# A change to a kernel

A Trainium2 kernel in Tile. Each change is traced through the code before it is run; then its result is given, and at the end why.

## The inputs

From the reference program:

~~~python
D_MODEL = 1024
BATCH = 1
SEQ = 512
DEPTH = 2
MIX_WIDTH = D_MODEL // 2
N_BRANCH = 3
NORM_EPS = 1e-6
SGU_GROUPS = 4
SGU_CHUNK = 128
SGU_WIDTH = MIX_WIDTH
SGU_GROUP_DIM = SGU_WIDTH // SGU_GROUPS
SWA_HEADS = 8
SWA_KV_HEADS = 2
SWA_HEAD_DIM = MIX_WIDTH // SWA_HEADS
SWA_GROUP = SWA_HEADS // SWA_KV_HEADS
WINDOW = 128
ROPE_THETA = 500000.0
ROPE_DIM = SWA_HEAD_DIM // 4
DN_HEADS = 4
DN_HEAD_DIM = MIX_WIDTH // DN_HEADS
DN_CONV = 4
DN_CHUNK = 64
D_FF = ((8 * D_MODEL // 3 + 255) // 256) * 256
IN_WIDTHS = (SGU_WIDTH, SGU_WIDTH,
             SWA_HEADS * SWA_HEAD_DIM, SWA_KV_HEADS * SWA_HEAD_DIM, SWA_KV_HEADS * SWA_HEAD_DIM,
             3 * MIX_WIDTH, MIX_WIDTH, DN_HEADS, DN_HEADS,
             N_BRANCH * D_MODEL)
IN_COLS = sum(IN_WIDTHS)
kernel_name = 'hybrid_gated_parallel_mixers'
_first_inputs = setup_inputs
~~~

The reference program's inputs, by name, type and shape:

~~~text
x: float32 [1, 512, 1024]
positions: int32 [1, 512]
attn_norm: float32 [2, 1024]
w_in: float32 [2, 1024, 6920]
sgu_ln_g: float32 [2, 512]
sgu_ln_b: float32 [2, 512]
sgu_w: float32 [2, 4, 128, 128]
sgu_b: float32 [2, 4, 128]
attn_sinks: float32 [2, 8]
dn_conv_w: float32 [2, 4, 1536]
dn_a_log: float32 [2, 4]
dn_dt_bias: float32 [2, 4]
dn_norm: float32 [2, 128]
w_branch: float32 [2, 3, 512, 1024]
w_out: float32 [2, 1024, 1024]
ffn_norm: float32 [2, 1024]
w_gate_up: float32 [2, 1024, 5632]
w_down: float32 [2, 2816, 1024]
final_norm: float32 [1024]
~~~

## The kernel

This version passes the check below. Parts that the changes do not touch are left out, as marked.

~~~python
import math
from contextlib import ExitStack
import numpy as np
import concourse.bass as bass
import concourse.tile as tile
from concourse import mybir
from concourse._compat import with_exitstack
F32 = mybir.dt.float32
F32R = mybir.dt.float32r
I32 = mybir.dt.int32
AF = mybir.ActivationFunctionType
ALU = mybir.AluOpType
PE = mybir.EngineType.PE
AX = mybir.AxisListType
P = 128
T = 512
NCH = T // P
D = 1024
KT = D // P
DEPTH = 2
FF = 2816
KF = FF // P
EPS = 1e-6
HEAD_PERM = [0, 4, 1, 5, 2, 6, 3, 7]
# ... lines 25 to 34 stand in the diff
@with_exitstack
def hybrid_kernel(ctx, tc, x0, pos, wi, wkv, wb, wo, wg, wd, gn, convw, lng, lnb, sguw, sgub,
                  sinks, alog, dtb, dnn, out, depth=DEPTH, dbg=None):
    nc = tc.nc
    PSUM = bass.MemoryType.PSUM
    dbg = dbg or {}
    const = ctx.enter_context(tc.tile_pool(name="const", bufs=1))
    lay = ctx.enter_context(tc.tile_pool(name="lay", bufs=1))
    base = ctx.enter_context(tc.tile_pool(name="base", bufs=1))
# ... lines 44 to 64 stand in the diff
    nc.gpsimd.memset(ones, 1.0)
    def tri(name, pattern, base_, cm, cmp):
        t = cst([P, P], name)
        nc.gpsimd.affine_select(t, ones, pattern=pattern, compare_op=cmp, fill=0.0, base=base_,
                                channel_multiplier=cm)
        return t
# ... lines 71 to 83 left out
    for b in LEVELS:
        t = cst([P, P], f"lm{b}")
        nc.gpsimd.tensor_tensor(t, blk[2 * b], blk[b], ALU.subtract)
# ... lines 87 to 101 left out
    def rope_tables():
        with tc.tile_pool(name="rope", bufs=1) as rp:
# ... lines 104 to 115 left out
            nc.vector.tensor_scalar(n, ang, 1.0 / (2 * math.pi), magic, ALU.mult, ALU.add)
            nc.vector.tensor_scalar(n, n, magic, None, ALU.subtract)
            nc.vector.tensor_scalar(nh, n, 1.0 / 4096, magic, ALU.mult, ALU.add)
            nc.vector.tensor_scalar(nh, nh, magic, 4096.0, ALU.subtract, ALU.mult)
            nc.vector.tensor_tensor(n, n, nh, ALU.subtract)
# ... lines 121 to 123 left out
            for c in (c1, c2, c3):
                for m in (nh, n):
                    nc.vector.scalar_tensor_tensor(ang, m, -c, ang, ALU.mult, ALU.add)
            lim = float(np.nextafter(np.float32(math.pi), np.float32(0)))
            nc.vector.tensor_scalar(ang, ang, lim, -lim, ALU.min, ALU.max)
            nc.scalar.activation(sinT, ang, AF.Sin)
            w = rp.tile([P, NCH, 8], F32, name="w")
            nc.vector.tensor_scalar(ang, ang, math.pi / 2, None, ALU.add)
            nc.vector.tensor_scalar(w, ang, math.pi, -2 * math.pi, ALU.is_gt, ALU.mult)
            nc.vector.tensor_tensor(ang, ang, w, ALU.add)
# ... lines 134 to 145 stand in the diff
        for i, (xh, xl) in enumerate(xs):
            sl = slice(off + i * P, off + (i + 1) * P)
            nc.tensor.matmul(ps, lhsT=wh[:, sl], rhs=xh, start=first and i == 0, stop=False)
            nc.tensor.matmul(ps, lhsT=wh[:, sl], rhs=xl, start=False, stop=False)
            nc.tensor.matmul(ps, lhsT=wl[:, sl], rhs=xh, start=False, stop=last and i == len(xs) - 1)
    def fm_tile(src, xs):
        ps = mm_bank()
        fm_acc(ps, wload(src), 0, xs, True, True)
        return ps
    def tm_group(srcs, width, xs):
        banks = [mm_bank() for _ in range(NCH)]
        for j, src in enumerate(srcs):
            wh, wl = wload(src, 2 * width)
            for c in range(NCH):
                tk = slice(c * P, (c + 1) * P)
                for kk in range(2):
                    xh, xl = xs[2 * j + kk]
# ... lines 163 to 168 left out
    gnt = cst([P, 2 * DEPTH + 1, KT], "gnt")
    nc.sync.dma_start(gnt, gn)
    def split_hl(k):
        return (base.tile([P, T], F32R, tag=f"hH{k}", name=nm("hH")),
                base.tile([P, T], F32R, tag=f"hL{k}", name=nm("hL")))
    class Norm:
        def __init__(self, gi, final=False):
            self.gi = gi
            self.final = final
            self.acc = rot("sqacc")
            self.xs = []
        def add(self, k, xt):
            g = gnt[:, self.gi, k:k + 1]
            if not self.final:
                xh, xl = split_hl(k)
                nc.scalar.activation(xh, xt, AF.Copy, scale=g)
                nc.vector.scalar_tensor_tensor(xl, xt, g, xh.bitcast(F32), ALU.mult, ALU.subtract)
                self.xs.append((xh, xl))
            if k == 0:
                nc.scalar.activation(self.acc, xt, AF.Square)
            else:
                sq = rot("sq")
# ... lines 191 to 197 stand in the diff
            ms = base.tile([P, NCH], F32, tag="ms", name=nm("ms"), bufs=2)
            nc.vector.tensor_scalar(ms, ps[:, :NCH], 1.0 / D, EPS, ALU.mult, ALU.add)
            self.rst = base.tile([P, NCH], F32, tag="rst", name=nm("rst"), bufs=2)
            nc.gpsimd.tensor_tensor(self.rst, ms, nhalf[:, :NCH], ALU.pow)
            dg = rot("dg")
# ... lines 203 to 209 stand in the diff
    xscr = dram.tile([KT, P, T], F32, name="xscr")
    def dump(name, ap):
        if name in dbg:
            nc.sync.dma_start(dbg[name], ap)
# ... lines 214 to 219 stand in the diff
            return t
        cw = lp([P, 12, 4], "cw", convw[l])
        snk = lp([P, 8], "snk", sinks[l])
        al = lp([P, 4], "al", alog[l])
        db = lp([P, 4], "db", dtb[l])
        dn = lp([P, P], "dn", dnn[l])
        wsT = lp([P, 4, P], "wsT", sguw[l])
        bsr = lp([P, 4, P], "bsr", sgub[l])
        nc.gpsimd.tensor_tensor(wsT, wsT, tri_le.unsqueeze(1).broadcast_to([P, 4, P]), ALU.mult)
        nsnk = lay.tile([P, 8], F32, tag="nsnk", name=nm("nsnk"))
        nc.vector.tensor_scalar(nsnk, snk, -1.0, None, ALU.mult)
        rst8 = lay.tile([P, NCH], F32, tag="rst8", name=nm("rst8"))
        nc.vector.tensor_scalar(rst8, rst, 0.125, None, ALU.mult)
# ... lines 233 to 243 stand in the diff
            nc.scalar.activation(vt[:, c, :], banks[c][:, 128:256], AF.Copy, scale=r)
            nc.vector.tensor_scalar(ba[:, c, :], banks[c][:, 256:264], r, None, ALU.mult)
        def small(name, n=16, bufs=1):
            return lay.tile([P, n], F32, tag=name, name=nm(name), bufs=bufs)
        def v44(t):
            return t.rearrange("p (c h) -> p c h", h=4)
        bet = small("bet")
        nc.vector.tensor_scalar(v44(bet), ba[:, :, 0:4], -1.0, 80.0, ALU.mult, ALU.min)
        nc.scalar.activation(bet, bet, AF.Exp)
        nc.vector.tensor_scalar(bet, bet, 1.0, None, ALU.add)
        nc.vector.reciprocal(bet, bet)
        sx = small("sx")
        nc.vector.tensor_tensor(v44(sx), ba[:, :, 4:8], db.unsqueeze(1).broadcast_to([P, NCH, 4]), ALU.add)
        se = small("se")
        nc.vector.scalar_tensor_tensor(se, sx, -1.0, sx, ALU.mult, ALU.min)
        nc.scalar.activation(se, se, AF.Exp)
        sz = small("sz")
        nc.vector.tensor_scalar(sz, se, 2.0, None, ALU.add)
# ... lines 262 to 267 left out
        for kk in (15, 13, 11, 9, 7, 5, 3):
            nc.vector.scalar_tensor_tensor(spl, spl, 1.0 / kk, sz2, ALU.add, ALU.mult)
        nc.vector.scalar_tensor_tensor(spl, spl, 1.0, sz, ALU.add, ALU.mult)
        nc.vector.tensor_scalar(sx, sx, 0.0, None, ALU.max)
        nc.vector.scalar_tensor_tensor(spl, spl, 2.0, sx, ALU.mult, ALU.add)
        ea = small("ea", 4)
        nc.scalar.activation(ea, al, AF.Exp)
# ... lines 275 to 298 stand in the diff
                    pre = rot("pre")
                    nc.vector.tensor_tensor(pre, ps, rep, ALU.mult)
                    cv = rot("cv")
                    nc.vector.tensor_scalar(cv, pre, cw[:, ti, 3:4], None, ALU.mult)
                    for i in (2, 1, 0):
                        n = 3 - i
                        nc.vector.scalar_tensor_tensor(cv[:, n:], pre[:, :T - n], cw[:, ti, i:i + 1], cv[:, n:],
                                                       ALU.mult, ALU.add)
                    nc.scalar.activation(pre, cv, AF.Tanh, scale=0.5)
                    nc.vector.scalar_tensor_tensor(dst, pre, 1.0, cv, ALU.add, ALU.mult)
                qk.append(t2)
                vv.append(tv)
            return qk, vv
        def dn_group(gi, qk, vv, wk):
            hs = [2 * gi, 2 * gi + 1]
            def wt(shape, name, bufs=1):
                return wk.tile(shape, F32, tag=name, name=nm(name), bufs=bufs)
            def h2(t):
                return t[:, :256].rearrange("p (h i) -> p h i", h=2)
            def bc(m):
                return m.unsqueeze(1).broadcast_to([P, 2, P])
            def colb(t, i):
                return t[:, i:i + 2].unsqueeze(2).broadcast_to([P, 2, P])
            blkscr = dram.tile([8, 16 * 1032], F32, name=nm("blkscr"), tag=f"blkscr{gi}")
            las, kns, fqs = [], [], []
# ... lines 324 to 331 stand in the diff
                    nc.tensor.transpose(pq[:, hl * P:(hl + 1) * P], qk[hl][1][:, tk], ident)
                ss = wt([P, 4], "ss", 4)
                jk = wt([P, P], "ojk", 2)
                for hl in range(2):
                    nc.scalar.activation(jk, pt[:, hl * P:(hl + 1) * P], AF.Square, accum_out=ss[:, hl:hl + 1])
                    nc.scalar.activation(jk, pq[:, hl * P:(hl + 1) * P], AF.Square, accum_out=ss[:, 2 + hl:3 + hl])
                nc.vector.tensor_scalar(ss, ss, 4 * EPS, None, ALU.add)
                nk = wt([P, 2], "nk", 2)
                nc.gpsimd.tensor_tensor(nk, ss[:, 0:2], half[:, :2], ALU.pow)
                sj = wt([P, 2], "sj", 2)
                nc.vector.reciprocal(sj, ss[:, 0:2])
                nc.vector.tensor_tensor(sj, sj, bet[:, col[0]:col[0] + 2], ALU.mult)
# ... lines 344 to 363 stand in the diff
                        nc.tensor.matmul(o[:, a, :], lhsT=qk[hl][0][:, tk], rhs=qk[hl][a][:, tk],
                                         start=True, stop=True)
                    nc.vector.scalar_tensor_tensor(la[:, hl], o, sj[:, hl:hl + 1], bc(dc[:, hl, :]),
                                                   ALU.mult, ALU.mult)
                las.append(la)
                nc.gpsimd.dma_start(blkscr[2 * c:2 * c + 2, :P * P].rearrange("h (j i) -> j h i", i=P), la[:, :, 0, :])
# ... lines 370 to 377 left out
            for i in range(1, 16):
# ... lines 379 to 381 left out
                nc.vector.tensor_reduce(tb[:, i, 0:i], v, axis=AX.X, op=ALU.add)
# ... lines 383 to 385 left out
            for t, n_ in ((tb, "t"), (ub, "u")):
                sc_ = dram.tile([64, 256], F32, name=nm("sc" + n_), tag=f"sc{n_}{gi}")
# ... lines 388 to 393 left out
            for c in range(NCH):
                tk = slice(c * P, (c + 1) * P)
                col = [4 * c + h for h in hs]
                la, kn = las[c], kns[c]
# ... lines 398 to 401 left out
                                                cc[:, 2 * c + hl, :].unsqueeze(1).broadcast_to([P, 8, 16]),
                                                blk[16].rearrange("p (n b) -> p n b", b=16), ALU.mult)
                    return t
                Tm = expand(tcol[0], "Tm")
                U = expand(tcol[1], "U")
# ... lines 407 to 419 stand in the diff
                                             start=True, stop=True)
                        nc.vector.tensor_tensor(Tm, Tm, h2(pz), ALU.subtract)
                        U = wt([P, 2, P], "U", 2)
                        for hl in range(2):
                            nc.vector.transpose(U[:, hl, :], Tm[:, hl, :])
                    else:
                        for hl in range(2):
                            nc.tensor.matmul(pz[:, hl * P:(hl + 1) * P], lhsT=ys[:, hl, :], rhs=U[:, hl, :],
                                             start=True, stop=True)
                            nc.tensor.matmul(pz[0:64, 256 + hl * 64:256 + (hl + 1) * 64], lhsT=U[0:64, hl, 0:64],
                                             rhs=ys[0:64, hl, 0:64], start=True, stop=True)
# ... lines 431 to 443 stand in the diff
                nc.vector.tensor_scalar(U[0:64, :, 64:128], pz[0:64, 0:128].rearrange("p (h i) -> p h i", h=2),
                                        -1.0, None, ALU.mult)
                if c == 0 and gi == 0:
# ... lines 447 to 453 stand in the diff
                                         start=True, stop=True)
                    for hl in range(2):
                        nc.vector.scalar_tensor_tensor(x_[:, hl, :], pk[:, hl * P:(hl + 1) * P],
                                                       negc[:, col[hl]:col[hl] + 1], kn[:, 1, hl, :],
# ... lines 458 to 464 stand in the diff
                y = wt([P, 2, P], "y", 1)
# ... lines 466 to 472 stand in the diff
                    Sn = wt([P, 2, P], "S", 2)
                    if c == 0:
                        nc.vector.tensor_copy(Sn, h2(pS))
                    else:
                        for hl in range(2):
                            nc.vector.scalar_tensor_tensor(Sn[:, hl, :], S[:, hl, :], ecd[:, col[hl]:col[hl] + 1],
                                                           pS[:, hl * P:(hl + 1) * P], ALU.mult, ALU.add)
# ... lines 480 to 491 stand in the diff
                if c > 0:
                    nc.vector.tensor_tensor(o_, h2(pa), o_, ALU.add)
                else:
                    nc.scalar.copy(o_, h2(pa))
                ms = wt([P, 2], "oms", 2)
# ... lines 497 to 501 left out
                nc.vector.scalar_tensor_tensor(f, fqs[c][:, 2:4], 4 * P * EPS, ms, ALU.mult, ALU.add)
                nc.gpsimd.tensor_tensor(f, f, nhalf[:, :2], ALU.pow)
                for hl in range(2):
                    zh = zg[c][:, hs[hl] * P:(hs[hl] + 1) * P]
                    nc.vector.scalar_tensor_tensor(zh, o_[:, hl, :], f[:, hl:hl + 1], zh, ALU.mult, ALU.mult)
        def gelu2(x):
            w = rot("gw")
            nc.scalar.activation(w, x, AF.Square)
# ... lines 510 to 535 stand in the diff
                nc.vector.bn_stats(st6, gv)
                mv = lay.tile([P, 2], F32, tag="mv", name=nm("mv"), bufs=2)
                nc.vector.bn_aggr(mv, st6)
                rs = lay.tile([P, 1], F32, tag="rs", name=nm("rs"), bufs=2)
                nc.vector.tensor_scalar(rs, mv[:, 1:2], 4 * EPS, None, ALU.add)
                nc.gpsimd.tensor_tensor(rs, rs, nhalf[:, 0:1], ALU.pow)
# ... lines 542 to 552 stand in the diff
                for g in range(4):
                    nc.gpsimd.tensor_tensor(mx[:, g, :], mx[:, g, :], us[g][:, tk], ALU.mult)
            return mxs
        def sgu_branch(mxs, aH, aL):
            for c in range(NCH):
                tk = slice(c * P, (c + 1) * P)
                for g in range(4):
# ... lines 560 to 575 stand in the diff
                rb = lay.tile([P, 8, 2, 8], F32, tag="rb", name=nm("rb"))[:, :nh]
                for a in range(2):
                    nc.gpsimd.tensor_tensor(ra[:, :, a, :], x4[:, :, a, :],
                                            cosT[:, c, :].unsqueeze(1).broadcast_to([P, nh, 8]), ALU.mult)
                    nc.gpsimd.tensor_tensor(rb[:, :, a, :], x4[:, :, a, :],
                                            sinT[:, c, :].unsqueeze(1).broadcast_to([P, nh, 8]), ALU.mult)
                nc.gpsimd.tensor_tensor(x4[:, :, 0, :], ra[:, :, 0, :], rb[:, :, 1, :], ALU.subtract)
                nc.gpsimd.tensor_tensor(x4[:, :, 1, :], ra[:, :, 1, :], rb[:, :, 0, :], ALU.add)
            for c in range(NCH):
# ... lines 585 to 597 stand in the diff
                nb = c - c0 + 1
                w = nb * P
# ... lines 600 to 608 stand in the diff
                        nc.tensor.matmul(o.rearrange("p (b t) -> p b t", t=P), lhsT=qT[rows, j, :],
                                         rhs=kT[rows, c0:c + 1, :], start=True, stop=True)
                        nc.vector.tensor_tensor_reduce(pr[:, a, :w], o,
                                                       amask[:, 2 - nb:, :].rearrange("p b t -> p (b t)"),
                                                       1.0, -3e38, ALU.add, ALU.max, accum_out=mxv[:, a:a + 1])
                    ng = lay.tile([P, 2], F32, tag="ng", name=nm("ng"), bufs=2)
                    nc.vector.scalar_tensor_tensor(ng, mxv, -1.0, nsnk[:, 2 * j:2 * j + 2], ALU.mult, ALU.min)
                    es = lay.tile([P, 2], F32, tag="es", name=nm("es"), bufs=2)
                    rsum = lay.tile([P, 2], F32, tag="rsum", name=nm("rsum"), bufs=2)
                    nc.vector.tensor_tensor(es, ng, nsnk[:, 2 * j:2 * j + 2], ALU.subtract)
                    nc.scalar.activation(es, es, AF.Exp)
                    for a in range(2):
# ... lines 621 to 636 stand in the diff
                            i = 2 * j + a
                            for bb in range(nb):
# ... lines 639 to 652 stand in the diff
                nc.scalar.copy(bH[i][:, tk], pt[:, i * P:(i + 1) * P])
# ... lines 654 to 677 stand in the diff
                z = zg[c]
                nc.scalar.activation(z, banks[c], AF.Tanh, scale=rsth[:, c:c + 1])
                nc.vector.scalar_tensor_tensor(z, z, 1.0, banks[c], ALU.add, ALU.mult)
# ... lines 681 to 721 stand in the diff
        nx = Norm(2 * l + 1)
        xold = x0 if l == 0 else xscr
        for m in range(KT):
            ps = fm_tile(wo[l, m], ms_)
            xt = rot("xt")
            nc.sync.dma_start(xt, xold[m])
            nc.vector.tensor_tensor(xt, ps, xt, ALU.add)
# ... lines 729 to 742 stand in the diff
                s = rot("s")
                nc.vector.tensor_tensor(s, pgt, rep2, ALU.mult)
# ... lines 745 to 752 stand in the diff
            nn = Norm(2 * DEPTH if last else 2 * l + 2, final=last)
            xf = []
            for m in range(KT):
                pd = mm_bank()
                for j, (k0, k1) in enumerate(((0, 8), (8, 16), (16, 22))):
# ... lines 758 to 764 stand in the diff
                nc.vector.tensor_tensor(xt, pd, xt, ALU.add)
                if not last:
                    nc.sync.dma_start(xscr[m], xt)
                nn.add(m, xt)
                xf.append(xt)
            nn.finish()
            if last:
                for m in range(KT):
                    nc.vector.scalar_tensor_tensor(xf[m], xf[m], gnt[:, nn.gi, m:m + 1], nn.rep,
                                                   ALU.mult, ALU.mult)
                    nc.sync.dma_start(out[m], xf[m])
        return nn
    norm = Norm(0)
    for k in range(KT):
        xt = rot("xt")
        nc.sync.dma_start(xt, x0[k])
        norm.add(k, xt)
# ... lines 782 to 785 left out
def _tiles_fm(w):
    K, C = w.shape
    return w.reshape(K // P, P, C // P, P).transpose(2, 1, 0, 3).reshape(C // P, P, K)
def _tiles_tm(w):
    K, C = w.shape
    return w.reshape(K // (2 * P), 2, P, C).transpose(0, 2, 1, 3).reshape(K // (2 * P), P, 2 * C)
def _rep(a):
    return np.ascontiguousarray(np.broadcast_to(a[..., None, :], a.shape[:-1] + (P,) + a.shape[-1:]))
def _layout(x, positions, attn_norm, w_in, sgu_ln_g, sgu_ln_b, sgu_w, sgu_b, attn_sinks, dn_conv_w, dn_a_log,
            dn_dt_bias, dn_norm, w_branch, w_out, ffn_norm, w_gate_up, w_down, final_norm):
    L = w_in.shape[0]
    cuts = np.cumsum([0, 512, 512, 512, 128, 128, 1536, 512, 4, 4, 3072])
    perm = np.concatenate([np.arange(h * 64, (h + 1) * 64) for h in HEAD_PERM])
    wi, wkv, wb, wg, wd, wo = [], [], [], [], [], []
    for l in range(L):
        u, v, q, k, vb, qkv, z, be, a, gt = [w_in[l][:, cuts[i]:cuts[i + 1]] for i in range(10)]
        wi.append(np.concatenate([_tiles_fm(qkv), _tiles_fm(u), _tiles_tm(q[:, perm]), _tiles_tm(v), _tiles_tm(z),
                                  _tiles_fm(gt)]))
# ... lines 804 to 814 left out
    gn = np.concatenate([np.stack([attn_norm, ffn_norm], axis=1).reshape(2 * L, D), final_norm[None]])
    return {
        "x0": x[0].T.reshape(KT, P, T),
        "pos": positions[0].reshape(NCH, P).T,
        "wi": np.stack(wi), "wkv": np.stack(wkv), "wb": np.stack(wb), "wo": np.stack(wo), "wg": np.stack(wg),
        "wd": np.stack(wd),
        "gn": gn.reshape(2 * L + 1, KT, P).transpose(2, 0, 1),
        "convw": dn_conv_w.reshape(L, 4, 12, P).transpose(0, 3, 2, 1),
        "lng": _rep(sgu_ln_g), "lnb": _rep(sgu_ln_b),
        "sguw": sgu_w.transpose(0, 3, 1, 2),
        "sgub": _rep(sgu_b.reshape(L, 512)).reshape(L, P, 4, P),
# ... lines 826 to 828 left out
_ORDER = ["x0", "pos", "wi", "wkv", "wb", "wo", "wg", "wd", "gn", "convw", "lng", "lnb", "sguw", "sgub", "sinks",
          "alog", "dtb", "dnn"]
def kernel(**inputs):
# ... lines 832 to 836 left out
    for name in _ORDER:
        a = np.ascontiguousarray(lay[name])
        arrays[f"in_{name}"] = a
        args.append(nc.dram_tensor(f"in_{name}", a.shape, mybir.dt.from_np(a.dtype), kind="ExternalInput").ap())
    out = nc.dram_tensor("out", (KT, P, T), F32, kind="ExternalOutput").ap()
# ... lines 842 to 845 left out
    return np.ascontiguousarray(o.reshape(D, T).T)[None]
~~~

## The check

Each version is built for the chip and then run in the instruction-level simulator with its race detector on. The run must end, and the outputs must be finite and agree with the reference within bounds. A version can fail by a data race, a semaphore race, a deadlock, NaN or inf, wrong values, a read of memory that it has not written, or a refusal by the build. The simulator fills memory that was never written with NaN and refuses most reads of bytes that still belong to an earlier tile. Tile gives a tile its slot at its first write; tiles of one tag take their slots in the order in which the code first writes them, while other ready work may be reordered; a deadlock over slots is found when the kernel is built.

## Change 1, to the kernel above

~~~diff
--- before.py
+++ after.py
@@ -25,10 +25,9 @@
 LEVELS = [16, 32]
 CI_QKV, CI_U, CI_Q, CI_V, CI_Z, CI_G = 0, 12, 16, 20, 24, 28
 N_CI = 52
-N_PAGES = 42
-N_ROT = 8
-N_PG2 = 10
-ORDER = ["d0", "z", "s0", "sgu", "d1", "s1", "att", "A", "B", "C"]
+PAGES = {"kv": 2, "aq": 4, "fm": 12, "zg": 4, "gv": 4, "ax": 8, "lk": 8, "gt": 4}
+N_ROT = 6
+PRIO = 6000
 def f32_bits(v, bits):
     m, e = math.frexp(v)
     return math.ldexp(round(m * (1 << bits)), e - bits)
@@ -44,21 +43,19 @@
     wst = ctx.enter_context(tc.tile_pool(name="wst", bufs=3))
     psum = ctx.enter_context(tc.tile_pool(name="psum", bufs=4, space=PSUM))
     dram = ctx.enter_context(tc.tile_pool(name="dram", bufs=1, space=bass.MemoryType.DRAM))
-    pages = ctx.enter_context(tc.tile_pool(name="pages", bufs=N_PAGES))
     uid = [0]
     def nm(s):
         uid[0] += 1
         return f"{s}_{uid[0]}"
-    def pgf(shape, name):
-        return pages.tile(shape, F32, tag="pg", name=nm(name))
+    pools = {}
+    def pg(tag, name, shape=(P, T), dt=F32):
+        return pools["mix"].tile(list(shape), dt, tag=tag, name=nm(name), bufs=PAGES[tag])
     def rot(name):
         return base.tile([P, T], F32, tag="rot", name=nm(name), bufs=N_ROT)
-    def pgr(name):
-        return pages.tile([P, T], F32R, tag="pg", name=nm(name))
     def mm_bank():
         return psum.tile([P, 512], F32, tag="mm", name=nm("mm"))
-    def mx_bank():
-        return psum.tile([P, 512], F32, tag="mx", name=nm("mx"))
+    def bank(tag):
+        return psum.tile([P, 512], F32, tag=tag, name=nm(tag), bufs=2)
     def cst(shape, name, dt=F32):
         return const.tile(shape, dt, name=name, tag=name)
     ones = cst([P, P], "ones")
@@ -134,12 +131,13 @@
             nc.vector.tensor_scalar(ang, ang, lim, -lim, ALU.min, ALU.max)
             nc.scalar.activation(cosT, ang, AF.Sin)
     def wload(src, n=1024):
-        st = wst.tile([P, 1024], F32, tag="st", name=nm("st"))
+        st = wst.tile([P, 1024], F32, tag="st", name=nm("st"), bufs=2)
         hi = wst.tile([P, 1024], F32R, tag="wh", name=nm("wh"))
         lo = wst.tile([P, 1024], F32R, tag="wl", name=nm("wl"))
-        nc.sync.dma_start(st[:, :n], src)
-        nc.scalar.copy(hi[:, :n], st[:, :n])
-        nc.vector.tensor_tensor(lo[:, :n], st[:, :n], hi[:, :n].bitcast(F32), ALU.subtract)
+        with tc.high_priority():
+            nc.sync.dma_start(st[:, :n], src)
+            nc.scalar.copy(hi[:, :n], st[:, :n])
+            nc.vector.tensor_tensor(lo[:, :n], st[:, :n], hi[:, :n].bitcast(F32), ALU.subtract)
         return hi, lo
     def fm_acc(ps, w, off, xs, first, last):
         wh, wl = w
@@ -191,7 +189,7 @@
                 nc.scalar.activation(sq, xt, AF.Square)
                 nc.gpsimd.tensor_tensor(self.acc, self.acc, sq, ALU.add)
         def finish(self):
-            ps = mx_bank()
+            ps = bank("pa")
             for c in range(NCH):
                 nc.tensor.matmul(ps[:, c:c + 1], lhsT=self.acc[:, c * P:(c + 1) * P], rhs=ones[:, 0:1],
                                  start=True, stop=True)
@@ -203,7 +201,7 @@
             nc.vector.tensor_tensor(dg.rearrange("p (c t) -> p c t", c=NCH),
                                     ident.unsqueeze(1).broadcast_to([P, NCH, P]),
                                     self.rst.unsqueeze(2).broadcast_to([P, NCH, P]), ALU.mult)
-            pr = mx_bank()
+            pr = bank("pa")
             nc.tensor.matmul(pr, lhsT=ones, rhs=dg, start=True, stop=True)
             self.rep = base.tile([P, T], F32, tag="rep", name=nm("rep"))
             nc.vector.tensor_copy(self.rep, pr)
@@ -214,6 +212,8 @@
     def layer(l, norm):
         xs = norm.xs
         rst, rep = norm.rst, norm.rep
+        mix = tc.tile_pool(name=f"mix{l}", bufs=1, reuse_waits="tile")
+        pools["mix"] = mix.__enter__()
         def lp(shape, name, src, pool=lay):
             t = pool.tile(shape, F32, tag=name, name=nm(name))
             nc.sync.dma_start(t, src)
@@ -233,11 +233,11 @@
         rsth = lay.tile([P, NCH], F32, tag="rsth", name=nm("rsth"))
         nc.vector.tensor_scalar(rsth, rst, 0.5, None, ALU.mult)
         def br_tiles():
-            return [pgr("brH") for i in range(4)], [pgr("brL") for i in range(4)]
-        kraw = pgf([P, NCH, P], "kraw")
+            return ([pg("ax", "brH", dt=F32R) for i in range(4)], [pg("ax", "brL", dt=F32R) for i in range(4)])
+        kraw = pg("kv", "kraw", [P, NCH, P])
         ba = lay.tile([P, NCH, 8], F32, tag="ba", name=nm("ba"))
         banks = tm_group([wkv[l, j] for j in range(4)], 264, xs)
-        vt = pgf([P, NCH, P], "vt")
+        vt = pg("kv", "vt", [P, NCH, P])
         for c in range(NCH):
             r = rst[:, c:c + 1]
             nc.scalar.activation(kraw[:, c, :], banks[c][:, 0:128], AF.Copy, scale=r)
@@ -275,24 +275,24 @@
         nc.vector.tensor_scalar(ea, ea, -1.0, None, ALU.mult)
         gg = small("gg")
         nc.vector.tensor_tensor(v44(gg), v44(spl), ea.unsqueeze(1).broadcast_to([P, NCH, 4]), ALU.mult)
-        pg = mx_bank()
+        pgs = bank("pa")
         for i, lt in enumerate((tri_le, tri_gt, ones)):
-            nc.tensor.matmul(pg[:, 16 * i:16 * i + 16], lhsT=lt, rhs=gg, start=True, stop=True)
+            nc.tensor.matmul(pgs[:, 16 * i:16 * i + 16], lhsT=lt, rhs=gg, start=True, stop=True)
         ex = small("ex", 48)
-        nc.scalar.activation(ex, pg[:, :48], AF.Exp)
+        nc.scalar.activation(ex, pgs[:, :48], AF.Exp)
         egc, ekd, ecd = ex[:, 0:16], ex[:, 16:32], ex[:, 32:48]
         negc = small("negc")
         nc.vector.tensor_scalar(negc, egc, -1.0, None, ALU.mult)
         dump("gg", gg)
         dump("ex", ex)
         dump("bet", bet)
-        zg = [pgf([P, T], "zg") for c in range(NCH)]
+        zg = [pg("zg", "zg", [P, T]) for c in range(NCH)]
         def dn_proj(gi):
             qk, vv = [], []
             for hl in range(2):
                 h = 2 * gi + hl
-                t2 = [pgf([P, T], "dk"), pgf([P, T], "dq")]
-                tv = pgf([P, T], "dv")
+                t2 = [pg("fm", "dk", [P, T]), pg("fm", "dq", [P, T])]
+                tv = pg("fm", "dv", [P, T])
                 for which, dst in ((1, t2[0]), (0, t2[1]), (2, tv)):
                     ti = which * 4 + h
                     ps = fm_tile(wi[l, CI_QKV + ti], xs)
@@ -324,8 +324,8 @@
             for c in range(NCH):
                 tk = slice(c * P, (c + 1) * P)
                 col = [4 * c + h for h in hs]
-                pt = mx_bank()
-                pq = mx_bank()
+                pt = bank("pd")
+                pq = bank("pd")
                 for hl in range(2):
                     nc.tensor.transpose(pt[:, hl * P:(hl + 1) * P], qk[hl][0][:, tk], ident)
                     nc.tensor.transpose(pt[:, 256 + hl * P:256 + (hl + 1) * P], vv[hl][:, tk], ident)
@@ -344,20 +344,20 @@
                 kds = wt([P, 2], "kds", 2)
                 nc.vector.tensor_tensor(kds, sj, ekd[:, col[0]:col[0] + 2], ALU.mult)
                 fqs.append(ss)
-                kn = pgf([P, 2, 2, P], "kn")
+                kn = pg("lk", "kn", [P, 2, 2, P])
                 nc.vector.tensor_tensor(kn[:, 0], pt[:, 0:256].rearrange("p (h d) -> p h d", h=2), colb(kds, 0), ALU.mult)
                 nc.vector.tensor_tensor(kn[:, 1], pt[:, 256:512].rearrange("p (h d) -> p h d", h=2), colb(nk, 0), ALU.mult)
                 kns.append(kn)
                 lg = wt([P, 2, P], "lg", 1)
-                pe_ = mx_bank()
+                pe_ = bank("pd")
                 for hl in range(2):
                     nc.gpsimd.tensor_scalar(lg[:, hl, :], tri_gt, gg[:, col[hl]:col[hl] + 1], 1.0, ALU.mult, ALU.mult)
                     nc.tensor.matmul(pe_[:, hl * P:(hl + 1) * P], lhsT=lg[:, hl, :], rhs=tri_le, start=True, stop=True)
                 dc = wt([P, 2, P], "dc", 2)
                 nc.scalar.activation(dc, h2(pe_), AF.Exp)
                 nc.gpsimd.tensor_tensor(dc, dc, bc(tri_le), ALU.mult)
-                pgm = mx_bank()
-                la = pgf([P, 2, 2, P], "la")
+                pgm = bank("pd")
+                la = pg("lk", "la", [P, 2, 2, P])
                 for hl in range(2):
                     o = pgm[:, hl * 256:(hl + 1) * 256].rearrange("p (a i) -> p a i", a=2)
                     for a in range(2):
@@ -407,13 +407,13 @@
                 for b in (16, 32):
                     bm = wt([P, 2, P], "bm", 2)
                     nc.gpsimd.tensor_tensor(bm, la[:, :, 0, :], bc(lm[b]), ALU.mult)
-                    py = mx_bank()
+                    py = bank("pd")
                     for hl in range(2):
                         nc.tensor.matmul(py[:, hl * P:(hl + 1) * P], lhsT=bm[:, hl, :], rhs=Tm[:, hl, :],
                                          start=True, stop=True)
                     ys = wt([P, 2, P], "ys", 2)
                     nc.scalar.copy(ys, h2(py))
-                    pz = mx_bank()
+                    pz = bank("pd")
                     if b == 16:
                         for hl in range(2):
                             nc.tensor.matmul(pz[:, hl * P:(hl + 1) * P], lhsT=U[:, hl, :], rhs=ys[:, hl, :],
@@ -431,13 +431,13 @@
                         nc.vector.tensor_tensor(Tm[0:64, :, 0:64], Tm[0:64, :, 0:64],
                                                 pz[0:64, 256:384].rearrange("p (h i) -> p h i", h=2), ALU.subtract)
                         nc.vector.tensor_tensor(U, U, h2(pz), ALU.subtract)
-                py = mx_bank()
+                py = bank("pd")
                 for hl in range(2):
                     nc.tensor.matmul(py[64:128, hl * 64:(hl + 1) * 64], lhsT=la[0:64, hl, 0, 64:128],
                                      rhs=Tm[0:64, hl, 0:64], start=True, stop=True)
                 ys = wt([P, 2, P], "ys", 2)
                 nc.scalar.copy(ys[64:128, :, 0:64], py[64:128, 0:128].rearrange("p (h i) -> p h i", h=2))
-                pz = mx_bank()
+                pz = bank("pd")
                 for hl in range(2):
                     nc.tensor.matmul(pz[0:64, hl * 64:(hl + 1) * 64], lhsT=ys[64:128, hl, 0:64],
                                      rhs=U[64:128, hl, 64:128], start=True, stop=True)
@@ -447,7 +447,7 @@
                     dump("U", U)
                     dump("la", la)
                 if c > 0:
-                    pk = mx_bank()
+                    pk = bank("pd")
                     x_ = wt([P, 2, P], "x")
                     for hl in range(2):
                         nc.tensor.matmul(pk[:, hl * P:(hl + 1) * P], lhsT=qk[hl][0][:, tk], rhs=S[:, hl, :],
@@ -458,7 +458,7 @@
                                                        ALU.mult, ALU.add)
                 else:
                     x_ = kn[:, 1]
-                pY = mx_bank()
+                pY = bank("pd")
                 for hl in range(2):
                     nc.tensor.matmul(pY[:, hl * P:(hl + 1) * P], lhsT=U[:, hl, :], rhs=x_[:, hl, :],
                                      start=True, stop=True)
@@ -466,7 +466,7 @@
                 nc.scalar.copy(y, h2(pY))
                 Sp = S
                 if c < NCH - 1:
-                    pS = mx_bank()
+                    pS = bank("pd")
                     for hl in range(2):
                         nc.tensor.matmul(pS[:, hl * P:(hl + 1) * P], lhsT=kn[:, 0, hl, :], rhs=y[:, hl, :],
                                          start=True, stop=True)
@@ -480,12 +480,12 @@
                     S = Sn
                 o_ = wt([P, 2, P], "o", 2)
                 if c > 0:
-                    pq = mx_bank()
+                    pq = bank("pd")
                     for hl in range(2):
                         nc.tensor.matmul(pq[:, hl * P:(hl + 1) * P], lhsT=qk[hl][1][:, tk], rhs=Sp[:, hl, :],
                                          start=True, stop=True)
                     nc.vector.tensor_tensor(o_, h2(pq), colb(egc, col[0]), ALU.mult)
-                pa = mx_bank()
+                pa = bank("pd")
                 for hl in range(2):
                     nc.tensor.matmul(pa[:, hl * P:(hl + 1) * P], lhsT=la[:, hl, 1, :], rhs=y[:, hl, :],
                                      start=True, stop=True)
@@ -510,26 +510,29 @@
             nc.vector.scalar_tensor_tensor(w, w, 1.0 / 0.044715, x, ALU.add, ALU.mult)
             nc.scalar.activation(w, w, AF.Tanh, scale=0.044715 * math.sqrt(2.0 / math.pi))
             nc.vector.scalar_tensor_tensor(x, w, 1.0, x, ALU.add, ALU.mult)
-        def sgu():
-            mxs = []
-            lg_ = pgf([P, T], "lng")
-            lb_ = pgf([P, T], "lnb")
+        def uv_proj():
+            lg_ = pg("ax", "lng", [P, T])
+            lb_ = pg("ax", "lnb", [P, T])
             nc.sync.dma_start(lg_, lng[l])
             nc.sync.dma_start(lb_, lnb[l])
             banks = tm_group([wi[l, CI_V + j] for j in range(4)], 512, xs)
             vns = []
             for c in range(NCH):
-                gv = pgf([P, T], "gv")
+                gv = pg("gv", "gv", [P, T])
                 nc.scalar.activation(gv, banks[c], AF.Copy, scale=rst[:, c:c + 1])
                 gelu2(gv)
                 vns.append(gv)
             us = []
             for m in range(4):
                 ps = fm_tile(wi[l, CI_U + m], xs)
-                u = pgf([P, T], "u")
+                u = pg("ax", "u", [P, T])
                 nc.vector.tensor_tensor(u, ps, rep, ALU.mult)
                 gelu2(u)
                 us.append(u)
+            return vns, us, (lg_, lb_)
+        def sgu(vns, us, ln):
+            mxs = []
+            lg_, lb_ = ln
             for c in range(NCH):
                 gv = vns[c]
                 st6 = lay.tile([P, 6], F32, tag="st6", name=nm("st6"), bufs=2)
@@ -542,11 +545,11 @@
                 nc.vector.tensor_scalar(gv, gv, mv[:, 0:1], rs, ALU.subtract, ALU.mult)
                 nc.gpsimd.tensor_tensor(gv, gv, lg_, ALU.mult)
                 nc.gpsimd.tensor_tensor(gv, gv, lb_, ALU.add)
-                pm = mx_bank()
+                pm = bank("pa")
                 for g in range(4):
                     nc.tensor.matmul(pm[:, g * P:(g + 1) * P], lhsT=gv[:, g * P:(g + 1) * P], rhs=wsT[:, g, :],
                                      start=True, stop=True)
-                mx = pgf([P, 4, P], "mxd")
+                mx = gv.rearrange("p (g t) -> p g t", g=4)
                 mxs.append(mx)
                 nc.vector.tensor_tensor(mx, pm.rearrange("p (g t) -> p g t", g=4), bsr, ALU.add)
                 tk = slice(c * P, (c + 1) * P)
@@ -560,16 +563,18 @@
                     nc.scalar.activation(aH[g][:, tk], mxs[c][:, g, :], AF.Copy, scale=0.5)
                     nc.vector.scalar_tensor_tensor(aL[g][:, tk], mxs[c][:, g, :], 0.5, aH[g][:, tk].bitcast(F32),
                                                    ALU.mult, ALU.subtract)
-        def attention():
-            obs = []
+        def q_proj():
             banks = tm_group([wi[l, CI_Q + j] for j in range(4)], 512, xs)
             qks = []
             for c in range(NCH):
-                qk = pgf([P, 8, 64], "aq")
+                qk = pg("aq", "aq", [P, 8, 64])
                 nc.scalar.activation(qk.rearrange("p h d -> p (h d)"), banks[c], AF.Copy,
                                      scale=rst8[:, c:c + 1])
                 qks.append(qk)
-            kT = pgf([P, NCH, P], "kT")
+            return qks
+        def attention(qks):
+            obs = []
+            kT = pg("ax", "kT", [P, NCH, P])
             def rope(t, c, nh):
                 x4 = t[:, :, 0:16].rearrange("p h (a d) -> p h a d", a=2)
                 ra = lay.tile([P, 8, 2, 8], F32, tag="ra", name=nm("ra"))[:, :nh]
@@ -585,13 +590,13 @@
                 qk = qks[c]
                 rope(qk, c, 8)
                 rope(kraw[:, c, :].rearrange("p (h d) -> p h d", h=2), c, 2)
-                pq = mx_bank()
-                pk = mx_bank()
+                pq = bank("pa")
+                pk = bank("pa")
                 for j in range(4):
                     nc.tensor.transpose(pq[:, j * P:(j + 1) * P],
                                         qk[:, 2 * j:2 * j + 2, :].rearrange("p h d -> p (h d)"), ident)
                 nc.tensor.transpose(pk[:, :P], kraw[:, c, :], ident)
-                qT = pgf([P, 4, P], "qT")
+                qT = pg("ax", "qT", [P, 4, P])
                 nc.scalar.copy(qT, pq.rearrange("p (j t) -> p j t", j=4))
                 nc.scalar.copy(kT[:, c, :], pk[:, :P])
                 c0 = max(c - 1, 0)
@@ -600,9 +605,9 @@
                 den = lay.tile([P, 8], F32, tag="den", name=nm("den"), bufs=2)
                 PT = []
                 for j in range(4):
-                    pl = mx_bank()
+                    pl = bank("pa")
                     mxv = lay.tile([P, 2], F32, tag="mxv", name=nm("mxv"), bufs=2)
-                    pr = pgf([P, 2, 256], "pr")
+                    pr = pg("ax", "pr", [P, 2, 256])
                     for a in range(2):
                         rows = slice(a * 64, (a + 1) * 64)
                         o = pl[:, a * 256:a * 256 + w]
@@ -621,16 +626,16 @@
                         nc.scalar.activation(pr[:, a, :w], pr[:, a, :w], AF.Exp, bias=ng[:, a:a + 1],
                                              accum_out=rsum[:, a:a + 1])
                     nc.vector.tensor_tensor(den[:, 2 * j:2 * j + 2], rsum, es, ALU.add)
-                    pp = mx_bank()
+                    pp = bank("pa")
                     for a in range(2):
                         for bb in range(nb):
                             i = a * nb + bb
                             nc.tensor.transpose(pp[:, i * P:(i + 1) * P], pr[:, a, bb * P:(bb + 1) * P], ident)
-                    pT = pgf([P, 4, P], "pT")
+                    pT = pg("ax", "pT", [P, 4, P])
                     nc.scalar.copy(pT[:, :2 * nb, :], pp[:, :2 * w].rearrange("p (i t) -> p i t", t=P))
                     PT.append(pT)
                 nc.vector.reciprocal(den, den)
-                po = mx_bank()
+                po = bank("pa")
                 with tc.manual_schedule(engines={PE}):
                     for j in range(4):
                         for a in range(2):
@@ -639,14 +644,14 @@
                                 nc.tensor.matmul(po[:, i * 64:(i + 1) * 64], lhsT=PT[j][:, a * nb + bb, :],
                                                  rhs=vt[:, c0 + bb, a * 64:(a + 1) * 64],
                                                  start=bb == 0, stop=bb == nb - 1)
-                ob = pgf([P, 8, 64], "ob")
+                ob = qk
                 nc.vector.tensor_tensor(ob, po.rearrange("p (h d) -> p h d", h=8),
                                         den.unsqueeze(2).broadcast_to([P, 8, 64]), ALU.mult)
                 obs.append(ob.rearrange("p h d -> p (h d)"))
             return obs
         def to_branch(srcs, bH, bL, c):
             tk = slice(c * P, (c + 1) * P)
-            pt = mx_bank()
+            pt = bank("pa")
             for i, s in enumerate(srcs):
                 nc.tensor.transpose(pt[:, i * P:(i + 1) * P], s, ident)
             for i in range(len(srcs)):
@@ -654,24 +659,29 @@
                 nc.vector.tensor_tensor(bL[i][:, tk], pt[:, i * P:(i + 1) * P], bH[i][:, tk].bitcast(F32),
                                         ALU.subtract)
         merged = [None] * KT
+        gts = {}
+        def gate(bi, m, tag):
+            pgt = fm_tile(wi[l, CI_G + bi * KT + m], xs)
+            gt = pg(tag, "gt")
+            with tc.high_priority():
+                nc.vector.tensor_tensor(gt, pgt, rep, ALU.mult)
+                nc.scalar.activation(gt, gt, AF.Tanh, scale=0.5)
+            gts[bi, m] = gt
         def branch(bi, bH, bL, first):
             bx = list(zip(bH, bL))
             w = None
             for m in range(KT):
-                pgt = fm_tile(wi[l, CI_G + bi * KT + m], xs)
-                gt = pgf([P, T], "gt")
-                nc.vector.tensor_tensor(gt, pgt, rep, ALU.mult)
-                nc.scalar.activation(gt, gt, AF.Tanh, scale=0.5)
                 if m % 2 == 0:
                     w = wload(wb[l, bi, m // 2])
                 pb = mm_bank()
                 fm_acc(pb, w, (m % 2) * 512, bx, True, True)
-                if first:
+                gt = gts[bi, m]
+                with tc.high_priority():
                     nc.vector.scalar_tensor_tensor(gt, gt, 1.0, pb, ALU.add, ALU.mult)
-                    merged[m] = gt
-                else:
-                    nc.vector.scalar_tensor_tensor(gt, gt, 1.0, pb, ALU.add, ALU.mult)
-                    nc.gpsimd.tensor_tensor(merged[m], merged[m], gt, ALU.add)
+                    if first:
+                        merged[m] = gt
+                    else:
+                        nc.gpsimd.tensor_tensor(merged[m], merged[m], gt, ALU.add)
         def z_proj():
             banks = tm_group([wi[l, CI_Z + j] for j in range(4)], 512, xs)
             for c in range(NCH):
@@ -681,41 +691,53 @@
                 zv = z.rearrange("p (h e) -> p h e", h=4)
                 nc.vector.scalar_tensor_tensor(zv, zv, rsth[:, c:c + 1], dn.unsqueeze(1).broadcast_to([P, 4, P]),
                                                ALU.mult, ALU.mult)
-        box, gens = {}, {}
+        box = {}
         with tc.tile_pool(name=f"dw{l}", bufs=1, reuse_waits="tile") as dw:
-            for step in ORDER:
-                if step in ("d0", "d1"):
-                    gi = int(step[1])
-                    gens[gi] = dn_group(gi, *dn_proj(gi), dw)
-                    next(gens[gi])
-                elif step in ("s0", "s1"):
-                    next(gens[int(step[1])], None)
-                elif step == "z":
-                    z_proj()
-                elif step == "sgu":
-                    mxs = sgu()
-                elif step == "att":
-                    obs = attention()
-                elif step in "ABC":
-                    H, L = box[step] = br_tiles()
-                    if step == "A":
-                        sgu_branch(mxs, H, L)
-                    elif step == "B":
-                        for c in range(NCH):
-                            to_branch([obs[c][:, i * P:(i + 1) * P] for i in range(4)], H, L, c)
-                    else:
-                        for gi in range(2):
-                            for c in range(NCH):
-                                to_branch([zg[c][:, (2 * gi + i) * P:(2 * gi + i + 1) * P] for i in range(2)],
-                                          H[2 * gi:2 * gi + 2], L[2 * gi:2 * gi + 2], c)
-                    branch("ABC".index(step), H, L, first=step == ORDER[-3])
+            f0 = dn_proj(0)
+            f1 = dn_proj(1)
+            z_proj()
+            with tc.high_priority(offset=PRIO):
+                for _ in dn_group(0, *f0, dw):
+                    pass
+                for _ in dn_group(1, *f1, dw):
+                    pass
+            qks = q_proj()
+            with tc.high_priority(offset=PRIO):
+                obs = attention(qks)
+            vns, us, ln = uv_proj()
+            with tc.high_priority(offset=PRIO):
+                mxs = sgu(vns, us, ln)
+            for m in range(KT):
+                gate(0, m, "fm")
+            for m in range(PAGES["gt"]):
+                gate(1, m, "gt")
+            H, L = box["A"] = br_tiles()
+            with tc.high_priority(offset=PRIO):
+                sgu_branch(mxs, H, L)
+            branch(0, H, L, True)
+            for m in range(PAGES["gt"], KT):
+                gate(1, m, "gt")
+            H, L = box["B"] = br_tiles()
+            with tc.high_priority(offset=PRIO):
+                for c in range(NCH):
+                    to_branch([obs[c][:, i * P:(i + 1) * P] for i in range(4)], H, L, c)
+            branch(1, H, L, False)
+            for m in range(KT):
+                gate(2, m, "gt")
+            H, L = box["C"] = br_tiles()
+            with tc.high_priority(offset=PRIO):
+                for gi in range(2):
+                    for c in range(NCH):
+                        to_branch([zg[c][:, (2 * gi + i) * P:(2 * gi + i + 1) * P] for i in range(2)],
+                                  H[2 * gi:2 * gi + 2], L[2 * gi:2 * gi + 2], c)
+            branch(2, H, L, False)
             for key in "ABC":
                 for i in range(4):
                     dump(f"out{key.lower()}{i}", box[key][0][i].bitcast(F32))
         ms_ = []
         for k in range(KT):
-            mh = pgr("mH")
-            ml_ = pgr("mL")
+            mh = pg("lk", "mH", dt=F32R)
+            ml_ = pg("aq" if k < 4 else "gv", "mL", dt=F32R)
             nc.scalar.activation(mh, merged[k], AF.Copy, scale=0.5)
             nc.vector.scalar_tensor_tensor(ml_, merged[k], 0.5, mh.bitcast(F32), ALU.mult, ALU.subtract)
             ms_.append((mh, ml_))
@@ -729,14 +751,11 @@
             nc.sync.dma_start(xscr[m], xt)
             nx.add(m, xt)
         nx.finish()
+        mix.__exit__(None, None, None)
         last = l == depth - 1
         with tc.tile_pool(name=f"ffn{l}", bufs=1, reuse_waits="tile") as fp:
             hx, rep2 = nx.xs, nx.rep
             act = []
-            def act_page(i):
-                if i < N_PG2 // 2:
-                    return fp.tile([P, T], F32R, tag="pg2", name=nm("act"), bufs=N_PG2)
-                return pgr("act")
             for i in range(KF):
                 pgt = fm_tile(wg[l, 2 * i], hx)
                 pup = fm_tile(wg[l, 2 * i + 1], hx)
@@ -745,8 +764,8 @@
                 nc.scalar.activation(s, s, AF.Silu)
                 nc.gpsimd.tensor_tensor(s, s, rep2, ALU.mult)
                 nc.vector.tensor_tensor(s, pup, s, ALU.mult)
-                ah = act_page(i)
-                al_ = act_page(i)
+                ah = fp.tile([P, T], F32R, tag=f"aH{i}", name=nm("aH"))
+                al_ = fp.tile([P, T], F32R, tag=f"aL{i}", name=nm("aL"))
                 nc.scalar.copy(ah, s)
                 nc.gpsimd.tensor_tensor(al_, s, ah.bitcast(F32), ALU.subtract)
                 act.append((ah, al_))
@@ -758,7 +777,7 @@
                     w = wload(wd[l, m, :, k0 * P:k1 * P], (k1 - k0) * P)
                     fm_acc(pd, w, 0, act[k0:k1], j == 0, j == 2)
                 if last:
-                    xt = pgf([P, T], "xf")
+                    xt = fp.tile([P, T], F32, tag=f"xf{m}", name=nm("xf"))
                 else:
                     xt = rot("xt")
                 nc.sync.dma_start(xt, xscr[m])
~~~

### Trace

1. The diff, in order.
- Constants: `N_PAGES`, `N_PG2`, `ORDER` go; `PAGES` gives eight tags with slot counts; `N_ROT` 8 to 6; `PRIO`.
- Pools: `pages` goes; `pg` takes tiles from `pools["mix"]`; `mx_bank` becomes `bank(tag)` with 2 banks each for "pa" and "pd".
- `wload`: "st" 3 to 2 slots, three instructions under `tc.high_priority()`.
- `finish`: `ps`, `pr` in "pa".
- `layer`: pool `mix{l}` opened by hand, closed after `nx.finish()`.
- `br_tiles` to "ax", `kraw`/`vt` to "kv", local `pg` renamed `pgs`, `zg` to "zg", DeltaNet inputs to "fm", `kn`/`la` to "lk", DeltaNet banks to "pd".
- `sgu` split into `uv_proj` and `sgu`; `mx` is now a view of `gv`.
- `attention` split from `q_proj`; `ob = qk`; `kT`, `qT`, `pr`, `pT` in "ax"; banks in "pa".
- `branch` loses its gate half to `gate(bi, m, tag)`, stored in `gts`.
- The step loop becomes straight code.
- `mH` in "lk", `mL` in "aq"/"gv"; FFN activations and `xf` get own tags in `fp`.

2. Space. Every mix page is 512 fp32, 2 KiB per partition. 2+4+12+4+4+8+8+4 = 46 pages, 92 KiB, against 84. "rot" drops from 16 to 12 KiB and "st" from 12 to 8 KiB. Net change while `dw` is open: 8-4-4 = 0 KiB. In the last FFN, 44 tiles plus 8 `xf` are 52 pages, 104 KiB; previously 42 pages plus 10 of "pg2" were also 52, and "rot" and "st" are smaller now. PSUM: 4 "mm" + 2 "pa" + 2 "pd" = 8 banks, the eight of 2 KiB that the Trainium skill's PSUM page gives. Space closes.

3. Do two "pd" banks suffice? First loop: `pt`, `pq` are live together; `pe_` needs one back. `pt` is last read by `kn[:, 1]`, `pq` by the second Square, both before `pe_`'s matmul in code. `pe_` is drained by `dc`, `pgm` by `la`. Second loop: `py` by `ys`, `pz` by the subtractions, `pk` by `x_`, `pY` by `y`, `pS` by `Sn`, `pq` by `o_`, `pa` by the final `o_`. Never more than two are needed at once on the printed lines.

4. "pa" in attention: `pq`, `pk` drained by the copies into `qT`, `kT`; then `pl` by the reduce, `pp` by the copy into `pT`, `po` by `ob`. `pm` and `to_branch`'s `pt` follow, each drained before the next needs it. No cycle.

5. "lk": group 0 writes `kn`, `la` for c = 0..3, exactly 8. Group 1's `kn` waits for group 0's second loop, which the code finishes first because `for _ in dn_group(0, *f0, dw)` runs it out. Eight `mH` come after group 1. Fine.

6. "ax": at c = 0, j = 3 the live tiles are `qT`, `kT`, `pT0..pT2`, `pr3`, then `pT3`: 7 of 8. For c = 1 and 3 only `kT` carries over, again 7. Then `lg_`, `lb_` and four `u`: 6, all read in `sgu`. A's 8 tiles follow `sgu`; B's 8 follow `branch(0, H, L, True)`, A's last reader when the dump is off. C's follow `branch(1, ...)`. Each set fits.

7. In-place views. Could `mx` over `gv` destroy data still wanted? `pm`'s four matmuls read `gv` before `nc.vector.tensor_tensor(mx, pm..., bsr, ALU.add)` writes it, and that add reads `pm` itself, so the write follows the reads. `ob = qk`: `po` depends on `pT`, thus on `pl`'s matmuls using `qT`, taken from `qk` by the transposes. Both safe, and "aq", "gv" are free for `mL` after the branches.

8. "fm": `dn_proj(0)` and `dn_proj(1)` write 6 each, 12. `gate(0, m, "fm")` needs 8 slots, released by the DeltaNet groups, which precede it and use no "mm" bank. These eight become `merged` and stay live until `mH`/`mL`. This closes.

9. "gt" has 4 slots. `for m in range(PAGES["gt"]): gate(1, m, "gt")` fills them with `gts[1, 0..3]`. Who releases them? Their last accessors are in `branch(1, H, L, False)`: `nc.vector.scalar_tensor_tensor(gt, gt, 1.0, pb, ...)` and `nc.gpsimd.tensor_tensor(merged[m], merged[m], gt, ALU.add)`. `branch(0, H, L, True)` reads only `gts[0, m]`, which are "fm".

10. After `branch(0)` the code runs `for m in range(PAGES["gt"], KT): gate(1, m, "gt")`, m = 4..7. That is four further tiles of "gt" with all four slots held. `gate(1, 4)` computes `pgt` into an "mm" bank; its reader `nc.vector.tensor_tensor(gt, pgt, rep, ALU.mult)` is also `gt`'s first write and needs a slot. It must wait for `branch(1)`, m = 0.

11. Can `branch(1)` run past the stalled gates? Its m = 0 trip does `pb = mm_bank()`. "mm" has 4 banks, and first writes of that tag keep code order: pgt4, pgt5, pgt6, pgt7, then `pb`. Each of the four `pgt` tiles is released only after its vector read, which needs a "gt" slot. So all four banks are taken when `pb` wants a fifth. The cycle: `gt[1,4]` waits for `gt[1,0]`'s release; that waits for the multiply by `pb[1,0]`; `pb[1,0]` waits for an "mm" bank; the banks wait for `gt[1,4]`.

12. Could priority break it? `with tc.high_priority()` surrounds the vector and scalar instructions but frees no slot; a reordering across tags leaves the order inside "mm" as written. Fewer pending gates would have left a bank free, but 8 - 4 = 4 gates equals the bank count exactly. The cycle stands on every schedule.

13. The third branch repeats it: `for m in range(KT): gate(2, m, "gt")` makes 8 tiles before `branch(2, ...)`; 0..3 fit, 4..7 hold the four banks. The remaining `fp` tags are written once each in their pool; "rot" carries `acc`, `xt`, `sq` or `dg` within 6.

14. Weighing: space, banks, "ax", "lk", "fm" and the in-place views close. The "gt"/"mm" cycle is certain and is met in layer 0, when slots are assigned at the build. The forecast is a deadlock found there.

Verdict before the run: it deadlocks (chance of passing: 3 in 100).

### Result

The version deadlocked.

~~~text
DeadlockException: Deadlock detected!
Tile tb_1774_8855 (needed by I-8856, InstMemset from kernel.py::375) is waiting for a slot of tag 'tb' of pool 'dw1' (bufs=1); all of that tag's slots are held by tb_1614_8336.
Tile brH_934_4381 (needed by I-4392, InstTensorCopy from kernel.py::658) is waiting for a slot of tag 'ax' of pool 'mix0' (bufs=8); all of that tag's slots are held by brH_862_3905, brH_863_3906, brH_864_3907, brH_865_3908, brL_866_3909, brL_867_3910, brL_868_3911, brL_869_3912.
Tile pa_944_4403 (needed by I-4404, InstMatmult from kernel.py::656) is waiting for a slot of tag 'pa' of pool 'psum' (bufs=2); all of that tag's slots are held by pa_942_4389, pa_943_4396.
Tile gt_846_3800 (needed by I-3801, InstTensorTensor from kernel.py::667) is waiting for a slot of tag 'gt' of pool 'mix0' (bufs=4); all of that tag's slots are held by gt_798_3488, gt_803_3522, gt_808_3556, gt_813_3590.
Tile mm_877_3971 (needed by I-3972, InstMatmult from kernel.py::146) is waiting for a slot of tag 'mm' of pool 'psum' (bufs=4); all of that tag's slots are held by mm_842_3769, mm_847_3803, mm_852_3837, mm_857_3871.
Tile wh_890_4074 (needed by I-4077, InstTensorCopy from kernel.py::139) is waiting for a slot of tag 'wh' of pool 'wst' (bufs=3); all of that tag's slots are held by wh_875_3966, wh_880_4002, wh_885_4038.
Tile st_900_4144 (needed by I-4147, InstDMACopy from kernel.py::138) is waiting for a slot of tag 'st' of pool 'wst' (bufs=2); all of that tag's slots are held by st_889_4073, st_895_4110.
If the tiles on a line above must be live at the same time, raise bufs= for their tag or give some of them another tag.
  line 861, in kernel: with tile.TileContext(nc) as tc:
~~~

## Trying a fix

Steps 9 to 11 found it: `gt_846` is `gate(1, 4)` facing the four held tiles `gt_798` to `gt_813`, and `mm_877` is the first `pb` of `branch(1, ...)` behind `mm_842` to `mm_857`. Step 13 names the same slip in the third branch. Each later gate has to follow its slot's last reader.

~~~diff
--- before.py
+++ after.py
@@ -683,4 +683,6 @@
                     else:
                         nc.gpsimd.tensor_tensor(merged[m], merged[m], gt, ALU.add)
+                if not first and m + PAGES["gt"] < KT:
+                    gate(bi, m + PAGES["gt"], "gt")
         def z_proj():
             banks = tm_group([wi[l, CI_Z + j] for j in range(4)], 512, xs)
@@ -716,6 +718,4 @@
                 sgu_branch(mxs, H, L)
             branch(0, H, L, True)
-            for m in range(PAGES["gt"], KT):
-                gate(1, m, "gt")
             H, L = box["B"] = br_tiles()
             with tc.high_priority(offset=PRIO):
@@ -723,5 +723,5 @@
                     to_branch([obs[c][:, i * P:(i + 1) * P] for i in range(4)], H, L, c)
             branch(1, H, L, False)
-            for m in range(KT):
+            for m in range(PAGES["gt"]):
                 gate(2, m, "gt")
             H, L = box["C"] = br_tiles()
~~~

Trip m of branches 1 and 2 now adds its gate into `merged[m]` before gate m + 4 asks for a slot, so four "gt" slots suffice and no pending gate keeps an "mm" bank from `pb`. No space is added. An odd trip reuses `w` across one gate's load, so two of three weight slots are held. The "ax", "pa" and "tb" waits look like consequences; a race or a second slot fault hidden by the build stop is the remaining risk. Chance of passing: 77 in 100.

The patched version passed the check.

The run confirms that with the three hunks together the build orders the whole kernel and the values agree; it was not run on a chip. No run tested a hunk alone. The patch cures the fault and keeps the split of `gate` from `branch`. It gives up part of the change: gates 4 to 7 of branches 1 and 2 are no longer coded ahead of their branch. The "ax", "pa", "tb", "wh" and "st" waits needed no repair of their own. The sentence before the patch that each later gate has to follow its slot's last reader is too strict for the code order: by step 12, a gate may be coded ahead of that reader as long as the waiting gates leave an "mm" bank for `pb`. No run tested such a version.

## Why change 1 failed

Two rules decide the case, both from the description of the check: tiles of one tag are first written in code order, and a deadlock over slots is found when the kernel is built. Before the change, `branch` made each gate immediately before the `pb` that consumes it, so a gate's bank was drained, and its page released where it did not become `merged[m]`, without waiting for a `pb` coded behind several other gates.

On a chip. The build stops while the instructions are being ordered, so no program exists and nothing reaches a chip.

The trace in hindsight. The forecast was right, and step 11 decided it. Step 3 is slightly false: "`pz` by the subtractions" misses the last `pz`, drained by the `tensor_scalar` by -1.0 into `U`; the two-bank count stands. Step 13's "within 6" was not added up: "rot" also carries `pre`, `cv`, `s` and the gelu `w`. The repeat in the third branch (step 13) was not run by itself, since the patched version cuts that loop to four gates. The patched version passes with the same tags and counts, so the space and slot doubts of steps 2 to 8 are settled for it.

To carry over. When a change moves producers ahead of their consumer, count the tiles made before the first consumer trip against the tag's slots, then check whether the stalled producers hold every slot of another tag, here the PSUM banks of "mm", that the consumer itself needs.
